# A change to a kernel

A Trainium2 kernel in Tile for eight cores. Each change is traced through the code before it is run; then its result is given, and at the end why.

## The inputs

From the reference program:

~~~python
D_MODEL = 2048
BATCH = 1
SEQ = 256
DEPTH = 1
HEAD_DIM = 128
MOBA_HEADS = 8
MOBA_BLOCK = 256
MOBA_TOPK = 3
MOBA_Q_CHUNK = 32
SB_HEADS = 8
SB_Q_BLOCK = 128
POOL_WINDOWS = (2, 4, 8, 16)
POOL_GROUPS = len(POOL_WINDOWS)
POOL_GROUP = 256
POOL_WIDTH = POOL_GROUP * POOL_GROUPS
MOBA_WIDTH = MOBA_HEADS * HEAD_DIM
SB_WIDTH = SB_HEADS * HEAD_DIM
N_BRANCH = 3
IN_WIDTH = 3 * MOBA_WIDTH + POOL_WIDTH + 3 * SB_WIDTH + N_BRANCH * D_MODEL
D_FF = -(-8 * D_MODEL // (3 * 256)) * 256
REL_BUCKETS = 32
REL_MAX_EXACT = 16
REL_MAX_DIST = 2048
EPS = 1e-6
NEG = -1e30
kernel_name = "hybrid_moba_pool_stickbreak_block"
_drawn_inputs = setup_float32
def setup_float32(seed: int = 0) -> dict:
    key = jax.random.key(0)
    ks = jax.random.split(key, 16)
    nrm = lambda k, shape, fan: jax.random.normal(k, shape, jnp.float32) * (fan ** -0.5)
    return {
        "x": jax.random.normal(ks[0], (BATCH, SEQ, D_MODEL), jnp.float32),
        "norm_mix": 1.0 + 0.02 * jax.random.normal(ks[1], (DEPTH, D_MODEL), jnp.float32),
        "norm_ffn": 1.0 + 0.02 * jax.random.normal(ks[2], (DEPTH, D_MODEL), jnp.float32),
        "w_in": nrm(ks[3], (DEPTH, D_MODEL, IN_WIDTH), D_MODEL),
        "w_pool": nrm(ks[4], (DEPTH, POOL_GROUPS, POOL_GROUP, POOL_GROUP), POOL_GROUP),
        "pool_scale": 1.0 + 0.02 * jax.random.normal(ks[5], (DEPTH, POOL_WIDTH), jnp.float32),
        "w_br_a": nrm(ks[6], (DEPTH, MOBA_WIDTH, D_MODEL), MOBA_WIDTH),
        "w_br_b": nrm(ks[7], (DEPTH, POOL_WIDTH, D_MODEL), POOL_WIDTH),
        "w_br_c": nrm(ks[8], (DEPTH, SB_WIDTH, D_MODEL), SB_WIDTH),
        "w_out": nrm(ks[9], (DEPTH, D_MODEL, D_MODEL), D_MODEL),
        "w_gate": nrm(ks[10], (DEPTH, D_MODEL, D_FF), D_MODEL),
        "w_up": nrm(ks[11], (DEPTH, D_MODEL, D_FF), D_MODEL),
        "w_down": nrm(ks[12], (DEPTH, D_FF, D_MODEL), D_FF),
        "rel_bias": 0.5 * jax.random.normal(ks[13], (MOBA_HEADS, REL_BUCKETS), jnp.float32),
        "norm_final": 1.0 + 0.02 * jax.random.normal(ks[14], (D_MODEL,), jnp.float32),
    }
def setup_float32(seed=0):
    import zlib
    import numpy as np
    out = dict(_drawn_inputs(seed))
    spreads = {}
    factors = {'norm_mix': 4.138, 'norm_ffn': 12.543, 'pool_scale': 6.064, 'norm_final': 7.749}
    for name, (base, spread) in spreads.items():
        noise = np.random.default_rng([zlib.crc32(name.encode()), seed]).standard_normal(out[name].shape)
        drawn = base * np.exp(spread * noise) if base else spread * noise
        out[name] = __import__('jax').numpy.asarray(drawn.astype(out[name].dtype))
    for name, factor in factors.items():
        out[name] = (out[name] * factor).astype(out[name].dtype)
    return out
def setup_inputs():
    return {k: jnp.asarray(v).astype(jnp.bfloat16) for k, v in setup_float32(0).items()}
~~~

## The kernel

This version passes the check below. Parts that the changes do not touch are left out, as marked.

~~~python
import math
import ml_dtypes
import numpy as np
import concourse.bass as bass
import concourse.tile as tile
from concourse import mybir
from concourse.libnrt import PhysicalAddress as PA
from concourse.libnrt import get_dma_mask_from_physical
from concourse.replica_groups import logical_to_physical_core_id
BF = mybir.dt.bfloat16
F32 = mybir.dt.float32
AF = mybir.ActivationFunctionType
ALU = mybir.AluOpType
AX = mybir.AxisListType
ET = mybir.EngineType
A8 = ("core_a", "core_b", "hbm")
GROUPS = [list(range(8))]
D = 2048
EPS = 1e-6
NEG = -1e30
SCALE = 128 ** -0.5
RD = D ** -0.5
RSQ = "abs_reciprocal_sqrt_and_small"
# ... lines 24 to 39 left out
def _bucket(d):
    n = np.maximum(d, 0)
    nf = np.maximum(n, 1).astype(np.float32)
    large = 16 + (np.log(nf / np.float32(16)) / np.float32(math.log(2048 / 16)) * 16).astype(np.int32)
    return np.where(n < 16, n, np.minimum(large, 31))
def _tables():
    dist = np.arange(384) - 127
    bias = np.zeros((34, 384), np.float32)
    ok = dist >= 0
    bias[_bucket(dist)[ok], np.arange(384)[ok]] = 1.0
    bias[32, 127] = NEG
    bias[33, ~ok] = NEG
    flags = np.zeros((8, 128, 32), np.float32)
    for c in range(8):
        fm = 1.0 if c < 4 else 0.0
        flags[c, :, 0] = fm
        flags[c, :, 1] = 1.0 - fm
        flags[c, :, 2] = -fm
        flags[c, :, 3] = fm - 1.0
        flags[c, 32, 4:6] = 1.0 - fm
        flags[c, 33, 4:6] = 1.0
        flags[c, :, 8:12] = np.arange(4) <= c // 2
        w = 2 << (c // 2)
        flags[c, :, 12] = 1.0 / w
        flags[c, :, 16:32] = w / np.minimum(np.arange(16) + (c % 2) * 128 + 1, w)
    return bias, flags
def kernel(tc, ins, outs):
    nc = tc.nc
    bf = ml_dtypes.bfloat16
    bias_np, flags_np = _tables()
    c_bias = nc.inline_tensor(bias_np.astype(bf), name="c_bias")
    c_flags = nc.inline_tensor(flags_np.reshape(1024, 32), name="c_flags")
    out = outs[0][0]
    from contextlib import ExitStack
    with ExitStack() as es:
        P = es.enter_context(tc.sbuf_pool(name="per", bufs=1))
        OV = es.enter_context(tc.sbuf_pool(name="ovl", bufs=1))
        T = es.enter_context(tc.sbuf_pool(name="tmp", bufs=2))
        ACC = es.enter_context(tc.psum_pool(name="acc", bufs=6))
        TP = es.enter_context(tc.psum_pool(name="tps", bufs=2))
        DR = es.enter_context(tc.tile_pool(name="drm", bufs=1, space=bass.MemoryType.DRAM))
        def acc(name):
            return ACC.tile([128, 512], F32, tag="acc", name=name)
        def tps(name, dt=F32):
            return TP.tile([128, 512 if dt == F32 else 1024], dt, tag="tp", name=name)
        yg = [P.tile([128, 8, 256], BF, name=f"yg{j}") for j in range(3)]
        mg = [[P.tile([128, 8, 128], BF, name=f"mg{t}{c}") for c in range(2)] for t in range(2)]
        hg = P.tile([128, 8, 2, 256], BF, name="hg")
        ssg = P.tile([128, 8, 2], F32, name="ssg")
        ag = [P.tile([128, 8, 256], BF, name=f"ag{i}") for i in range(5)]
        agh = P.tile([128, 8, 256], BF, name="agh")
        fin = [P.tile([128, 8, 256], BF, name=f"fin{t}") for t in range(2)]
        ssf = [P.tile([128, 8, 1], F32, name=f"ssf{t}") for t in range(2)]
        upeer = P.tile([128, 2, 144], F32, name="upeer")
        n_sem = 1 + 3 + 4 + 4 + 1 + 6 + 6
        shared = [
            *(y[:] for y in yg), *(m[:] for mt in mg for m in mt), hg[:], ssg[:], *(a[:] for a in ag), agh[0:64], upeer[:], *(f[:] for f in fin + ssf),
        ]
        g16 = P.tile([16, 128], BF, name="g16")
        idb = P.tile([128, 128], BF, name="idb")
        biasE = P.tile([34, 384], BF, name="biasE")
        relr = P.tile([32, 2], BF, name="relr")
        hold = P.tile([1, 1], BF, name="hold")
        pid = nc.sync.partition_id()
        pid_g = nc.gpsimd.partition_id()
        cc = es.enter_context(tc.collective(replica_groups=GROUPS, shared_outs=shared, sems=n_sem))
        es.enter_context(tc.manual_schedule(engines={ET.PE, ET.Activation, ET.DVE, ET.SP, ET.Pool}))
        sem_at = [0]
        def send(dst, src, pattern, acquire, behind=None):
            s = cc.sems[sem_at[0]]
            sem_at[0] += 1
            if behind is not None:
                nc.gpsimd.tensor_copy(hold[:], behind)
            inc = cc.remote_dma_broadcast_einops(dst, src, remote_sem=s, repeat=pattern)
            cc.wait_inc(s, inc, acquire=[acquire])
        AG = "R p f -> S p R f"
        stream = []
        def load(dst, src, ahead=2.6):
            i = nc.sync.dma_start(out=dst, in_=src)
            queued = 0.0
            for j in range(len(stream) - 1, -1, -1):
                if queued >= ahead or len(stream) - j > 7:
                    tc.add_manual_dep(
                        i.ins, stream[j][0].ins.name,
                        mybir.DependencyInfo(mybir.DependencyClass.Sync, mybir.DependencyReason.DATA),
                        reason="weights stream",
                    )
                    break
                queued += stream[j][1]
            stream.append((i, math.prod(dst.shape) * 2 / 330e3))
            return i
        xt = OV.tile([128, 2, D], BF, name="xt", offset=57344)
        wqkv = OV.tile([128, 16, 3, 256], BF, name="wqkv", offset=0)
        wgt = OV.tile([128, 16, 3, 256], BF, name="wgt", offset=24576)
        wu = OV.tile([128, 8, 256], BF, name="wu", offset=49152)
        wdn = OV.tile([128, 8, 5, 256], BF, name="wdn", offset=0)
        wgu2 = OV.tile([128, 16, 2, 448], BF, name="wgu2", offset=24576 + 4096)
        wbr = [OV.tile([128, 8, 256], BF, name=f"wbr{j}", offset=4096 * j) for j in range(3)]
        wout = OV.tile([128, 16, 256], BF, name="wout", offset=12288)
        wgu1 = OV.tile([128, 16, 2, 256], BF, name="wgu1", offset=74240)
        wdnh = OV.tile([128, 4, 256], BF, name="wdnh", offset=20480)
        wgh = OV.tile([128, 16, 2, 64], BF, name="wgh", offset=57344)
        xT = OV.tile([128, 16, 272], BF, name="xT", offset=65536)
        xh = OV.tile([128, 8, 256], BF, name="xh", offset=74240)
        obs = [OV.tile([128, 8, 256], BF, name=f"ob{t}", offset=65536 + 4096 * t) for t in range(2)]
        x_v = ins["x"][0].rearrange("(t p) d -> p t d", p=128)
        w_in = ins["w_in"][0]
        qkv_base = (pid // 4) * 4096 + (pid % 4) * 256
        w_qkv_v = w_in[:, bass.ds(qkv_base, 3072)].rearrange("(j p) (b c) -> p j b c", p=128, c=1024)[:, :, :, 0:256]
        w_u_v = w_in.rearrange("(j e p) c -> p j e c", e=2, p=128)[:, :, bass.ds(pid % 2, 1), bass.ds(3072 + (pid // 2) * 256, 256)]
        w_g_v = w_in[:, 7168:13312].rearrange("(j p) (b c) -> p j b c", p=128, c=2048)[:, :, :, bass.ds(pid * 256, 256)]
        for i in range(4):
            nc.scalar.dma_start(out=xt[:, :, 256 * i : 256 * i + 256], in_=x_v[:, :, 256 * i : 256 * i + 256])
            if i == 1:
                nc.scalar.dma_start(out=g16[:], in_=ins["norm_mix"][0].rearrange("(j p) -> j p", p=128))
        nc.gpsimd.memset(idb[:], 1.0)
        nc.gpsimd.affine_select(out=idb[:], in_=idb[:], pattern=[[-1, 128]], compare_op=ALU.is_equal, fill=0.0, base=0, channel_multiplier=1)
        load(wqkv[:, 0], w_qkv_v[:, 0], 4.5)
        load(wqkv[:, 1], w_qkv_v[:, 1], 4.5)
        flg = P.tile([128, 32], F32, name="flg")
        load(flg[:], c_flags[bass.ds(pid * 128, 128), :], 4.5)
        for k in range(2, 4):
            load(wqkv[:, k], w_qkv_v[:, k], 4.5)
        nc.scalar.dma_start(out=relr[:], in_=ins["rel_bias"].rearrange("h b -> b h"), allow_slow_non_contiguous=True)
        nc.scalar.dma_start(out=biasE[:], in_=c_bias[:, :])
        for i in range(1, 4):
            if i > 1:
                xc = slice(512 * i, 512 * i + 512)
                load(xt[:, :, xc], x_v[:, :, xc], 4.5)
            for k in range(4 * i, 4 * i + 4):
                load(wqkv[:, k], w_qkv_v[:, k], 4.5)
        nc.scalar.preload_act_table_set(RSQ)
        for i in range(2):
            load(wu[:, 4 * i : 4 * i + 4].unsqueeze(2), w_u_v[:, 4 * i : 4 * i + 4])
        wpl = P.tile([128, 2, 256], BF, name="wpl")
        load(wpl[:], ins["w_pool"][0, 0].rearrange("(c p) n -> p c n", p=128))
        psc = P.tile([128, 2], BF, name="psc")
        load(psc[:], ins["pool_scale"][0].rearrange("(c p) -> p c", p=128), 4.5)
        for b in (1, 0, 2):
            for i in range(4):
                load(wgt[:, 4 * i : 4 * i + 4, b], w_g_v[:, 4 * i : 4 * i + 4, b])
        gff = P.tile([128, 2], BF, name="gff")
        gfr = P.tile([1, 256], BF, name="gfr")
        load(gfr[:], ins["norm_final"][:].unsqueeze(0), 4.5)
        load(gff[:], ins["norm_ffn"][0].rearrange("(c p) -> p c", p=128), 4.5)
        for j, n in ((2, "w_br_b"), (0, "w_br_a"), (1, "w_br_c")):
            for i in range(2):
                load(wbr[j][:, 4 * i : 4 * i + 4], ins[n][0].rearrange("(j p) c -> p j c", p=128)[:, 4 * i : 4 * i + 4])
        w_out_v = ins["w_out"][0].rearrange("(j p) c -> p j c", p=128)
        wg_v = ins["w_gate"][0].rearrange("(j p) c -> p j c", p=128)
        wup_v = ins["w_up"][0].rearrange("(j p) c -> p j c", p=128)
        def after(i, producer):
            tc.add_manual_dep(
                i.ins, producer.ins.name,
                mybir.DependencyInfo(mybir.DependencyClass.Sync, mybir.DependencyReason.DATA),
                reason="exchange before weights",
            )
        zer = P.tile([128, 512], BF, name="zer")
        nc.vector.memset(zer[:], 0.0)
        warm = acc("warm")
        for _ in range(5):
            nc.tensor.matmul(warm[:], zer[:, 0:128], zer[:], start=True, stop=True)
        onesf = P.tile([128, 128], F32, name="onesf")
        nc.vector.memset(onesf[:], 1.0)
        onesb = P.tile([128, 1], BF, name="onesb")
        nc.vector.memset(onesb[:], 1.0)
        nc.gpsimd.memset(zer[0:1, 256:384], 1.0)
        epst = P.tile([128, 1], F32, name="epst")
        nc.vector.memset(epst[:], EPS)
        seg = P.tile([128, 384], BF, name="seg")
        nc.vector.memset(seg[:], 1.0)
        nc.vector.memset(seg[:, 128:129], 0.0)
        idf = P.tile([128, 128], F32, name="idf")
        gT = P.tile([128, 16], F32, name="gT")
        gp = tps("gp", BF)
        nc.tensor.transpose(gp[:, 0:16], g16[:], idb[0:16, 0:16])
        nc.vector.tensor_copy(gT[:], gp[:, 0:16])
        nc.vector.tensor_copy(idf[:], idb[:])
        def rstd_of(ssum, n, name):
            r = P.tile([128, n], F32, name=name)
            nc.scalar.activation(r[:], ssum, AF.Abs_reciprocal_sqrt, bias=epst[:])
            return r
        def across(r, name):
            p = tps(name + "p")
            for t in range(2):
                dg = T.tile([128, 128], F32, name="dg")
                nc.vector.tensor_scalar(dg[:], idf[:], r[:, t : t + 1], None, ALU.mult)
                nc.tensor.matmul(p[:, t * 128 : t * 128 + 128], onesf[:], dg[:], start=True, stop=True)
            b = P.tile([128, 272], F32, name=name)
            nc.vector.tensor_copy(b[:, 16:272], p[:, 0:256])
            return b
        def two(b):
            return b[:, 16:272].unsqueeze(1).to_broadcast([128, 2, 256])
        def v2(ap):
            return ap.rearrange("p (c f) -> p c f", c=2)
        def mm(o, l, r, first, last):
            nc.tensor.matmul(o, l, r, start=first, stop=last, skip_group_check=True)
        ssx = P.tile([128, 2, 4], F32, name="ssx")
        q_ps, k_ps, v_ps = acc("q"), acc("k"), acc("v")
        def turn(j):
            tp = tps("xtp", BF)
            for kk in range(2):
                k = 2 * j + kk
                for t in range(2):
                    nc.tensor.transpose(tp[:, kk * 256 + t * 128 : kk * 256 + t * 128 + 128], xt[:, t, k * 128 : k * 128 + 128], idb[:])
            for kk in range(2):
                k = 2 * j + kk
                nc.vector.tensor_scalar(xT[:, k, 16:272], tp[:, kk * 256 : kk * 256 + 256], gT[:, k : k + 1], None, ALU.mult)
        def squares(i):
            for t in range(2):
                xs = xt[:, t, 512 * i : 512 * i + 512]
                junk = T.tile([128, 512], BF, tag="jk", name=f"jk{t}")
                nc.scalar.activation(junk[:], xs, AF.Square, scale=RD, accum_out=ssx[:, t, i : i + 1])
        def qkv(j):
            for kk in range(2):
                k = 2 * j + kk
                st, sp = k == 0, k == 15
                for b, ps in ((0, q_ps), (1, k_ps)):
                    for h in range(2):
                        mm(ps[:, h * 256 : h * 256 + 256], wqkv[:, k, b, h * 128 : h * 128 + 128], xT[:, k, 16:272], st and h == 0, sp)
                for t in range(2):
                    mm(v_ps[:, t * 256 : t * 256 + 256], xT[:, k, 16 + t * 128 : 144 + t * 128], wqkv[:, k, 2, :], st and t == 0, sp)
        relT = P.tile([34, 2], BF, name="relT")
        bv = DR.tile([2, 384], BF, name="bv")
        bvs = P.tile([2, 384], BF, name="bvs")
        msk = P.tile([128, 2, 384], BF, name="msk")
        def distances():
            nc.vector.tensor_scalar(relT[0:32, :], relr[:], flg[0:32, 0:1], None, ALU.mult)
            nc.vector.tensor_copy(relT[32:34, :], flg[32:34, 4:6])
            bvp = tps("bvp")
            nc.tensor.matmul(bvp[0:2, 0:384], relT[:], biasE[:], start=True, stop=True)
            nc.scalar.copy(bvs[:], bvp[0:2, 0:384])
            nc.gpsimd.dma_start(out=bv[:], in_=bvs[:])
        def masks():
            row = bv[0:1, :]
            skew = bass.AP(tensor=row.tensor, offset=row.offset, ap=[[1, 128], [384, 2], [1, 256]])
            nc.gpsimd.dma_start(out=msk[:, :, 128:384], in_=skew)
        nc.gpsimd.memset(xT[:, :, 0:16], 0.0)
        turn(0)
        nc.tensor.matmul(warm[:], zer[:, 0:128], zer[:], start=True, stop=True)
        for j in range(8):
            if j < 7:
                turn(j + 1)
            qkv(j)
            if j == 1:
                distances()
            if j == 3:
                masks()
            ks = slice(2 * j, 2 * j + 2)
            nc.gpsimd.tensor_copy(xh[:, j : j + 1, :], xT[:, ks, 16:272][:, bass.ds(pid_g % 2, 1), :])
            if j % 2:
                squares(j // 2)
        nc.gpsimd.tensor_copy(msk[:, :, 0:128], msk[:, :, 128:256])
        xo = P.tile([128, 2, 256], BF, name="xo")
        nc.gpsimd.tensor_copy(xo[:], xt[:, :, bass.ds(pid_g * 256, 256)])
        ss2 = P.tile([128, 2], F32, name="ss2")
        nc.vector.tensor_reduce(ss2[:], ssx[:], AX.X, ALU.add)
        rstd = rstd_of(ss2[:], 2, "rstd")
        rB = across(rstd, "rB")
        qT = P.tile([128, 2, 256], BF, name="qT")
        kT = P.tile([128, 2, 256], BF, name="kT")
        vs = P.tile([128, 2, 256], BF, name="vs")
        nc.vector.tensor_tensor(qT[:], v2(q_ps[:]), two(rB), ALU.mult)
        nc.vector.tensor_tensor(kT[:, :, ::-1], v2(k_ps[:]), two(rB), ALU.mult)
        for t in range(2):
            nc.scalar.activation(vs[:, t, :], v_ps[:, t * 256 : t * 256 + 256], AF.Copy, scale=rstd[:, t : t + 1])
        nc.scalar.preload_act_table_set("natural_log_exp_and_others")
        u_ps = acc("u")
        def pool_in(ks):
            for k in ks:
                for c in range(2):
                    mm(u_ps[:, c * 256 : c * 256 + 256], wu[:, k, c * 128 : c * 128 + 128], xh[:, k, :], k == 0 and c == 0, k == 7)
        pT = P.tile([128, 2, 128], BF, name="pT")
        ul = OV.tile([128, 2, 2, 144], F32, name="ul", offset=74240 + 4096)
        nc.gpsimd.memset(ul[:, 0, :, 0:16], 0.0)
        ysend = [P.tile([128, 256], BF, name=f"ys{j}") for j in range(3)]
        def pool_sum():
            nc.vector.tensor_tensor(ul[:, 0, :, 16:144], v2(u_ps[:])[:, :, 0:128], two(rB)[:, :, 0:128], ALU.mult)
            nc.vector.tensor_tensor(ul[:, 1], v2(u_ps[:])[:, :, 112:256], two(rB)[:, :, 112:256], ALU.mult)
            s = cc.sems[sem_at[0]]
            sem_at[0] += 1
            for arm in tc.SwitchCoreId([ET.Pool], n=128):
                rank = arm.logical % 8
                to = PA.from_phys(logical_to_physical_core_id(arm.logical - rank + (rank ^ 1)))
                cc.remote_dma(
                    upeer[:], ul[:, 1 - rank % 2], remote_sem=s, pid=to.pnc, routing_id=to.rid,
                    dma_engine_mask=get_dma_mask_from_physical(arm.pa.phys, to.phys),
                )
                cc.wait_inc(s, get_dma_mask_from_physical(to.phys, arm.pa.phys).bit_count(), acquire=[upeer[:]])
            uT = OV.tile([128, 2, 144], F32, name="uT", offset=74240 + 4096 + 2304)
            nc.gpsimd.tensor_tensor(uT[:], ul[:, bass.ds(pid_g % 2, 1)].squeeze(1), upeer[:], ALU.add)
            sums = [OV.tile([128, 2, 144], F32, name=f"sum{i}", offset=74240 + 4096 + 2304 + 1152 * (i + 1)) for i in range(2)]
            cur, lo = uT, 0
            for j in range(4):
                d, new = 1 << j, sums[j % 2]
                lo += d
                on = flg[:, 8 + j : 9 + j].unsqueeze(2).to_broadcast([128, 2, 144 - lo])
                nc.gpsimd.tensor_tensor(new[:, :, lo:], cur[:, :, lo - d : 144 - d], on, ALU.mult)
                nc.gpsimd.tensor_tensor(new[:, :, lo:], new[:, :, lo:], cur[:, :, lo:], ALU.add)
                cur = new
            nc.gpsimd.tensor_tensor(cur[:, :, 16:32], cur[:, :, 16:32], flg[:, 16:32].unsqueeze(1).to_broadcast([128, 2, 16]), ALU.mult)
            yield
            nc.vector.scalar_tensor_tensor(pT[:], cur[:, :, 16:], flg[:, 12:13], uT[:, :, 16:], ALU.mult, ALU.subtract)
        def pool_y():
            yp = acc("yp")
            for o in range(2):
                for c in range(2):
                    mm(yp[:, o * 128 : o * 128 + 128], wpl[:, c, o * 128 : o * 128 + 128], pT[:, c, :], o == 0 and c == 0, c == 1)
            pscF = P.tile([128, 2], F32, name="pscF")
            nc.vector.tensor_copy(pscF[:], psc[:])
            for o in range(2):
                last_y = nc.vector.tensor_scalar(ysend[2][:, o * 128 : o * 128 + 128], yp[:, o * 128 : o * 128 + 128], pscF[:, o : o + 1], None, ALU.mult)
            send(yg[2][:], ysend[2][:], AG, yg[2][:])
            for i in range(4):
                ld = load(wout[:, 4 * i : 4 * i + 4], w_out_v[:, 4 * i : 4 * i + 4])
                if i == 0:
                    after(ld, last_y)
        fm, fs, nfm, nfs = (flg[:, i : i + 1] for i in range(4))
        parts = (slice(0, 128), slice(128, 384))
        s_ps, ab = [None, None], [None, None]
        def scores(h):
            s_ps[h] = s = acc("s")
            mm(s[:, 0:128], qT[:, h, 0:128], kT[:, h, 128:256], True, True)
            mm(s[:, 128:384], qT[:, h, 128:256], kT[:, h, :], False, True)
        def soft(h):
            zm = T.tile([128, 384], F32, name="zm")
            nc.vector.scalar_tensor_tensor(zm[:], s_ps[h][:, 0:384], SCALE, msk[:, h, :], ALU.mult, ALU.add)
            yield
            na = T.tile([128, 384], F32, name="na")
# ... lines 369 to 374 left out
            mx = T.tile([128, 2], F32, name="mx")
# ... lines 376 to 378 left out
            nb = T.tile([128, 2], F32, name="nb")
# ... lines 380 to 383 left out
            cum = T.tile([128, 384], F32, name="cum")
# ... lines 385 to 388 left out
            ssum = T.tile([128, 2], F32, name="ssum")
# ... lines 390 to 392 left out
            rs = T.tile([128, 2], F32, name="rs")
# ... lines 394 to 397 left out
            ab[h] = T.tile([128, 384], BF, name="ab")
# ... lines 399 to 401 left out
        def mix_t(h):
            tp = tps("atp", BF)
            for i in range(3):
                nc.tensor.transpose(tp[:, i * 128 : i * 128 + 128], ab[h][:, i * 128 : i * 128 + 128], idb[:])
            aT = T.tile([128, 384], BF, name="aT")
            nc.vector.tensor_copy(aT[:], tp[:, 0:384])
            return aT
        def mix_y(h, aT):
            y = acc("y")
            mm(y[:, 0:256], vs[:, 0, h * 128 : h * 128 + 128], aT[:, 0:256], True, False)
            mm(y[:, 128:256], vs[:, 1, h * 128 : h * 128 + 128], aT[:, 256:384], False, True)
            nc.scalar.copy(ysend[h][:], y[:, 0:256])
            send(yg[h][:], ysend[h][:], AG, yg[h][:])
        sg = P.tile([128, 3, 2, 256], BF, name="sg")
        gz = OV.tile([128, 3, 2, 256], F32, name="gz", offset=57344)
        g_ps = {}
        def gates(b, c, ks=range(16)):
            if c == 0 and ks[0] == 0:
                g_ps[b] = acc("g")
            for k in ks:
                mm(g_ps[b][:, c * 256 : c * 256 + 256], wgt[:, k, b, c * 128 : c * 128 + 128], xT[:, k, 16:272], k == 0 and c == 0, k == 15)
        def gates_out(b):
            nc.vector.tensor_tensor(gz[:, b], v2(g_ps[b][:]), two(rB), ALU.mult)
        pool_in(range(0, 6))
        scores(0)
        scores(1)
        both = [soft(0), soft(1)]
        for _ in range(3):
            next(both[0])
        pool_in(range(6, 8))
        for n in range(16):
            for g in list(both):
                if next(g, "end") == "end":
                    both.remove(g)
                if n == 12 and g is both[0]:
                    gates(1, 0)
                    gates(1, 1)
                    gates(0, 0)
                    gates(0, 1, range(0, 9))
                    aT0 = mix_t(0)
            if n == 4:
                pooled = pool_sum()
                next(pooled)
        gates(0, 1, range(9, 12))
        mix_y(0, aT0)
        gates(0, 1, range(12, 16))
        gates(2, 0, range(0, 2))
        aT1 = mix_t(1)
        gates(2, 0, range(2, 6))
        next(pooled, None)
        mix_y(1, aT1)
        gates(2, 0, range(6, 11))
        pool_y()
# ... lines 455 to 458 left out
        for b in (1, 0):
            nc.scalar.activation(sg[:, b], gz[:, b], AF.Sigmoid)
        g2_ps = [g_ps[2], tps("g2t")]
        def last_gate(t, ks):
            for k in ks:
                o = g2_ps[0][:, 256:384] if t == 0 else g2_ps[1][:, 0:128]
                mm(o, wgt[:, k, 2, 128:256], xT[:, k, 16 + 128 * t : 144 + 128 * t], t == 1 and k == 0, k == 15)
        last_gate(0, range(16))
        nc.vector.tensor_tensor(gz[:, 2, 0], g2_ps[0][:, 0:256], rB[:, 16:272], ALU.mult)
# ... lines 468 to 470 left out
        gfb = P.tile([128, 256], BF, name="gfb")
# ... lines 472 to 474 left out
        gffF = P.tile([128, 2], F32, name="gffF")
        nc.vector.tensor_copy(gffF[:], gff[:])
        ms = [[P.tile([128, 128], BF, name=f"ms{t}{c}") for c in range(2)] for t in range(2)]
        hs = [[P.tile([128, 128], BF, name=f"hs{t}{c}") for c in range(2)] for t in range(2)]
        h2 = P.tile([128, 2, 2, 128], BF, name="h2")
        sss = P.tile([128, 2], F32, name="sss")
        sqs = []
        halves = (slice(0, 128), slice(128, 256))
        cut = halves
        rest = [(k, b, v) for k in range(4) for b, v in ((0, wg_v), (1, wup_v))]
        def load_rest(n, producer):
            for _ in range(n):
                k, b, v = rest.pop(0)
                s = slice(4 * k, 4 * k + 4)
                ld = load(wgu1[:, s, b], v[:, s, 0:256])
                if producer is not None:
                    after(ld, producer)
        load_rest(1, None)
        for t in range(2):
# ... lines 494 to 508 left out
            tb = [T.tile([128, 2, 128], F32, tag=f"tb{c}", name=f"tb{c}") for c in range(2)]
            for c in range(2):
                for r in range(8):
                    mm(bp[c][:, 0:128], wbr[2][:, r, cut[c]], yg[2][:, r - r % 2 + t, cut[r % 2]], r == 0, r == 7)
                nc.vector.tensor_tensor(tb[c][:], v2(ac[c][:, 0:256]), sg[:, 0::2, c, ts], ALU.mult)
                if c == 0:
                    nc.vector.tensor_tensor(tb[c][:, 0], tb[c][:, 0], tb[c][:, 1], ALU.add)
            for c in range(2):
                if c == 1:
                    nc.vector.tensor_tensor(tb[c][:, 0], tb[c][:, 0], tb[c][:, 1], ALU.add)
                nc.vector.tensor_tensor(tb[c][:, 1], bp[c][:, 0:128], sg[:, 1, c, ts], ALU.mult)
                done = nc.vector.tensor_tensor(ms[t][c][:], tb[c][:, 0], tb[c][:, 1], ALU.add)
                send(mg[t][c][:], ms[t][c][:], AG, mg[t][c][:])
                if (t, c) == (0, 1):
                    load_rest(2, done)
        for t in range(2):
            h_ps = [acc("h") for c in range(2)]
            for c in range(2):
                mm(h_ps[c][:, 0:128], xo[:, t, cut[c]], idb[:], True, False)
            sq = T.tile([128, 2, 128], BF, tag="sq", name="sq")
            for c, odd in ((0, 0), (0, 1), (1, 0), (1, 1)) if t == 0 else ((0, 0), (1, 0), (0, 1), (1, 1)):
                o = h_ps[c][:, 0:128]
                for k in range(odd, 16, 2):
                    mm(o, wout[:, k, cut[c]], mg[t][odd][:, k // 2, :], False, k == 15)
                if not odd:
                    continue
                done = nc.vector.tensor_scalar(hs[t][c][:], o, gffF[:, c : c + 1], None, ALU.mult)
                send(hg[:, :, t, cut[c]], hs[t][c][:], AG, hg[:, :, t, cut[c]])
                nc.scalar.activation(sq[:, c, :], o, AF.Square, scale=RD)
                nc.scalar.copy(h2[:, c, t, :], o)
                if t == 0:
# ... lines 540 to 550 left out
        gu_ps = {}
        def ffn_mm(tiles, hv, ks):
            for k in ks:
                for i in tiles:
# ... lines 555 to 566 left out
        def ffn_out(i):
            ps = gu_ps[i]
            gzf = T.tile([128, 256], F32, tag="gz", name="fgz")
            nc.vector.tensor_tensor(gzf[:], ps[:, 0:256], rB2[:, 16:272], ALU.mult)
            sl = T.tile([128, 256], BF, name="fsl")
            nc.scalar.activation(sl[:], gzf[:], AF.Silu)
            uz = T.tile([128, 256], BF, name="fuz")
            nc.vector.tensor_tensor(uz[:], ps[:, 256:512], rB2[:, 16:272], ALU.mult)
            a = T.tile([128, 256], BF, name="fa")
# ... lines 576 to 595 left out
        for ks in (range(8, 12), range(12, 16)):
            for t in range(2):
                ffn_mm((0, 1), t, ks)
        st2 = P.tile([128, 2], F32, name="st2")
# ... lines 600 to 606 left out
        ps = acc("gu")
        def half_mm(ks):
            for k in ks:
                nc.tensor.matmul(
                    v2(ps[:, 0:256]), wgh[:, k].rearrange("p b c -> p (b c)"),
                    hg[:, k // 2, :, (k % 2) * 128 : (k % 2) * 128 + 128], start=k == 0, stop=k == 15,
                )
# ... lines 614 to 620 left out
        gzf = T.tile([128, 256], F32, tag="gz", name="fgz")
        nc.vector.tensor_tensor(gzf[0:64, :], ps[0:64, 0:256], rB2[0:64, 16:272], ALU.mult)
        sl = T.tile([128, 256], BF, name="fsl")
        nc.scalar.activation(sl[0:64, :], gzf[0:64, :], AF.Silu)
        uz = T.tile([128, 256], BF, name="fuz")
        nc.vector.tensor_tensor(uz[0:64, :], ps[64:128, 0:256], rB2[64:128, 16:272], ALU.mult)
        a = T.tile([128, 256], BF, name="fa")
# ... lines 628 to 632 left out
        nc.scalar.preload_act_table_set(RSQ)
        def residual(d_ps, t, cs):
            for c in range(2):
                lo, hi = max(cs.start, 128 * c), min(cs.stop, 128 * c + 128)
                if lo < hi:
                    mm(d_ps[:, lo - cs.start : hi - cs.start], h2[:, c, t, :], idb[:, lo - 128 * c : hi - 128 * c], lo == cs.start, False)
        def down(d_ps, t, cs, tiles, rs=range(8)):
            o = d_ps[:, 0 : cs.stop - cs.start]
            for i in tiles:
                if i == 5:
                    for r in range(4):
                        mm(o, agh[:, 2 * r, halves[t]], wdnh[:, r, cs], False, r == 3)
                else:
                    for r in rs:
                        mm(o, ag[i][:, r, halves[t]], wdn[:, r, i, cs], False, False)
        rows = (slice(0, 64), slice(64, 128))
        fss = [P.tile([128, 1], F32, name=f"fss{t}") for t in range(2)]
        fsd = [P.tile([128, 256], BF, name=f"fsd{t}") for t in range(2)]
        def ship(t):
            def squares():
                junk = T.tile([128, 256], F32, tag="f1k", name="fjk")
                nc.scalar.activation(junk[:], d[t][:, 0:256], AF.Square, scale=RD, accum_out=fss[t][:])
# ... lines 655 to 680 left out
        def final_rstd(t):
            sf = P.tile([128, 1], F32, name=f"sf{t}")
            nc.vector.tensor_reduce(sf[:], ssf[t][:].rearrange("p r o -> p o r"), AX.X, ALU.add)
            rf.append(rstd_of(sf[:], 1, f"rf{t}"))
# ... lines 685 to 695 left out
~~~

## The check

Each version is built for the chip and then run in the instruction-level simulator with its race detector on. The run must end, and the outputs must be finite and agree with the reference within bounds. A version can fail by a data race, a semaphore race, a deadlock, NaN or inf, wrong values, a read of memory that it has not written, or a refusal by the build. The simulator fills memory that was never written with NaN and refuses most reads of bytes that still belong to an earlier tile. Tile gives a tile its slot at its first write; tiles of one tag take their slots in the order in which the code first writes them, while other ready work may be reordered; a deadlock over slots is found when the kernel is built. The race detector takes semaphore waits and drains, with what follows from them, as order. Queue order serves between TensorE's matmuls and transposes, except in the row-tile case below; on another engine it does not order a compute instruction's write after an earlier compute instruction's read, whatever the distance. It also counts as data races, when nothing orders them, two engines on one PSUM bank and 32-partition quadrant, reads included; two matmuls from different row tiles of one tiling mode into one bank and quadrant; and two Pool instructions in which different Q7 cores both read or both write the same 16 partitions, the cores being counted from each operand's start partition. A wait on an engine's compute instruction covers its earlier compute instructions. Most reads of SBUF or PSUM bytes last written under another tensor's name are refused, padding included.

## Change 1, to the kernel above

~~~diff
--- before.py
+++ after.py
@@ -61,7 +61,10 @@
         flags[c, :, 8:12] = np.arange(4) <= c // 2
         w = 2 << (c // 2)
         flags[c, :, 12] = 1.0 / w
-        flags[c, :, 16:32] = w / np.minimum(np.arange(16) + (c % 2) * 128 + 1, w)
+        flags[c, :, 13] = w
+        flags[c, :, 14] = -np.minimum(np.arange(128) + 1, w)
+        flags[c, :, 15] = -w
+        flags[c, :, 16:32] = 1.0 / np.minimum(np.arange(16) + 1, w)
     return bias, flags
 def kernel(tc, ins, outs):
     nc = tc.nc
@@ -90,7 +93,7 @@
         agh = P.tile([128, 8, 256], BF, name="agh")
         fin = [P.tile([128, 8, 256], BF, name=f"fin{t}") for t in range(2)]
         ssf = [P.tile([128, 8, 1], F32, name=f"ssf{t}") for t in range(2)]
-        upeer = P.tile([128, 2, 144], F32, name="upeer")
+        upeer = P.tile([128, 2, 128], BF, name="upeer")
         n_sem = 1 + 3 + 4 + 4 + 1 + 6 + 6
         shared = [
             *(y[:] for y in yg), *(m[:] for mt in mg for m in mt), hg[:], ssg[:], *(a[:] for a in ag), agh[0:64], upeer[:], *(f[:] for f in fin + ssf),
@@ -102,7 +105,6 @@
         hold = P.tile([1, 1], BF, name="hold")
         pid = nc.sync.partition_id()
         pid_g = nc.gpsimd.partition_id()
-        cc = es.enter_context(tc.collective(replica_groups=GROUPS, shared_outs=shared, sems=n_sem))
         es.enter_context(tc.manual_schedule(engines={ET.PE, ET.Activation, ET.DVE, ET.SP, ET.Pool}))
         sem_at = [0]
         def send(dst, src, pattern, acquire, behind=None):
@@ -128,7 +130,7 @@
                 queued += stream[j][1]
             stream.append((i, math.prod(dst.shape) * 2 / 330e3))
             return i
-        xt = OV.tile([128, 2, D], BF, name="xt", offset=57344)
+        xr = OV.tile([128, 16, 256], BF, name="xr", offset=57344)
         wqkv = OV.tile([128, 16, 3, 256], BF, name="wqkv", offset=0)
         wgt = OV.tile([128, 16, 3, 256], BF, name="wgt", offset=24576)
         wu = OV.tile([128, 8, 256], BF, name="wu", offset=49152)
@@ -142,32 +144,37 @@
         xT = OV.tile([128, 16, 272], BF, name="xT", offset=65536)
         xh = OV.tile([128, 8, 256], BF, name="xh", offset=74240)
         obs = [OV.tile([128, 8, 256], BF, name=f"ob{t}", offset=65536 + 4096 * t) for t in range(2)]
-        x_v = ins["x"][0].rearrange("(t p) d -> p t d", p=128)
         w_in = ins["w_in"][0]
         qkv_base = (pid // 4) * 4096 + (pid % 4) * 256
         w_qkv_v = w_in[:, bass.ds(qkv_base, 3072)].rearrange("(j p) (b c) -> p j b c", p=128, c=1024)[:, :, :, 0:256]
         w_u_v = w_in.rearrange("(j e p) c -> p j e c", e=2, p=128)[:, :, bass.ds(pid % 2, 1), bass.ds(3072 + (pid // 2) * 256, 256)]
         w_g_v = w_in[:, 7168:13312].rearrange("(j p) (b c) -> p j b c", p=128, c=2048)[:, :, :, bass.ds(pid * 256, 256)]
-        for i in range(4):
-            nc.scalar.dma_start(out=xt[:, :, 256 * i : 256 * i + 256], in_=x_v[:, :, 256 * i : 256 * i + 256])
-            if i == 1:
-                nc.scalar.dma_start(out=g16[:], in_=ins["norm_mix"][0].rearrange("(j p) -> j p", p=128))
+        def after(i, producer):
+            tc.add_manual_dep(
+                i.ins, producer.ins.name,
+                mybir.DependencyInfo(mybir.DependencyClass.Sync, mybir.DependencyReason.DATA),
+                reason="order of the transfers",
+            )
+        def x_in(i):
+            return nc.scalar.dma_start_transpose(out=xr[:, 4 * i : 4 * i + 4, :], in_=ins["x"][0][:, 512 * i : 512 * i + 512])
+        x_in(0)
+        nc.scalar.dma_start(out=g16[:], in_=ins["norm_mix"][0].rearrange("(j p) -> j p", p=128))
         nc.gpsimd.memset(idb[:], 1.0)
         nc.gpsimd.affine_select(out=idb[:], in_=idb[:], pattern=[[-1, 128]], compare_op=ALU.is_equal, fill=0.0, base=0, channel_multiplier=1)
-        load(wqkv[:, 0], w_qkv_v[:, 0], 4.5)
-        load(wqkv[:, 1], w_qkv_v[:, 1], 4.5)
+        x_in(1)
         flg = P.tile([128, 32], F32, name="flg")
-        load(flg[:], c_flags[bass.ds(pid * 128, 128), :], 4.5)
-        for k in range(2, 4):
-            load(wqkv[:, k], w_qkv_v[:, k], 4.5)
+        ws = []
+        for k in range(16):
+            ws.append(load(wqkv[:, k], w_qkv_v[:, k], 4.5))
+            if k == 2:
+                load(flg[:], c_flags[bass.ds(pid * 128, 128), :], 4.5)
+        after(x_in(2), ws[1])
         nc.scalar.dma_start(out=relr[:], in_=ins["rel_bias"].rearrange("h b -> b h"), allow_slow_non_contiguous=True)
         nc.scalar.dma_start(out=biasE[:], in_=c_bias[:, :])
-        for i in range(1, 4):
-            if i > 1:
-                xc = slice(512 * i, 512 * i + 512)
-                load(xt[:, :, xc], x_v[:, :, xc], 4.5)
-            for k in range(4 * i, 4 * i + 4):
-                load(wqkv[:, k], w_qkv_v[:, k], 4.5)
+        after(x_in(3), ws[4])
+        dist = P.tile([128, 256], F32, name="dist")
+        nc.gpsimd.iota(dist[:], pattern=[[1, 256]], base=0, channel_multiplier=-1, allow_small_or_imprecise_dtypes=True)
+        cc = es.enter_context(tc.collective(replica_groups=GROUPS, shared_outs=shared, sems=n_sem))
         nc.scalar.preload_act_table_set(RSQ)
         for i in range(2):
             load(wu[:, 4 * i : 4 * i + 4].unsqueeze(2), w_u_v[:, 4 * i : 4 * i + 4])
@@ -188,12 +195,6 @@
         w_out_v = ins["w_out"][0].rearrange("(j p) c -> p j c", p=128)
         wg_v = ins["w_gate"][0].rearrange("(j p) c -> p j c", p=128)
         wup_v = ins["w_up"][0].rearrange("(j p) c -> p j c", p=128)
-        def after(i, producer):
-            tc.add_manual_dep(
-                i.ins, producer.ins.name,
-                mybir.DependencyInfo(mybir.DependencyClass.Sync, mybir.DependencyReason.DATA),
-                reason="exchange before weights",
-            )
         zer = P.tile([128, 512], BF, name="zer")
         nc.vector.memset(zer[:], 0.0)
         warm = acc("warm")
@@ -204,6 +205,8 @@
         onesb = P.tile([128, 1], BF, name="onesb")
         nc.vector.memset(onesb[:], 1.0)
         nc.gpsimd.memset(zer[0:1, 256:384], 1.0)
+        onesq = P.tile([128, 128], BF, name="onesq")
+        nc.vector.memset(onesq[:], 1.0)
         epst = P.tile([128, 1], F32, name="epst")
         nc.vector.memset(epst[:], EPS)
         seg = P.tile([128, 384], BF, name="seg")
@@ -234,22 +237,25 @@
             return ap.rearrange("p (c f) -> p c f", c=2)
         def mm(o, l, r, first, last):
             nc.tensor.matmul(o, l, r, start=first, stop=last, skip_group_check=True)
-        ssx = P.tile([128, 2, 4], F32, name="ssx")
         q_ps, k_ps, v_ps = acc("q"), acc("k"), acc("v")
-        def turn(j):
-            tp = tps("xtp", BF)
-            for kk in range(2):
-                k = 2 * j + kk
-                for t in range(2):
-                    nc.tensor.transpose(tp[:, kk * 256 + t * 128 : kk * 256 + t * 128 + 128], xt[:, t, k * 128 : k * 128 + 128], idb[:])
-            for kk in range(2):
-                k = 2 * j + kk
-                nc.vector.tensor_scalar(xT[:, k, 16:272], tp[:, kk * 256 : kk * 256 + 256], gT[:, k : k + 1], None, ALU.mult)
+        sqx = []
+        def gain(i):
+            for k in range(4 * i, 4 * i + 4):
+                nc.vector.tensor_scalar(xT[:, k, 16:272], xr[:, k, :], gT[:, k : k + 1], None, ALU.mult)
         def squares(i):
-            for t in range(2):
-                xs = xt[:, t, 512 * i : 512 * i + 512]
-                junk = T.tile([128, 512], BF, tag="jk", name=f"jk{t}")
-                nc.scalar.activation(junk[:], xs, AF.Square, scale=RD, accum_out=ssx[:, t, i : i + 1])
+            sq = T.tile([128, 4, 256], BF, tag="sqx", name="sqx")
+            nc.scalar.activation(sq[:], xr[:, 4 * i : 4 * i + 4, :], AF.Square, scale=RD)
+            sqx.append(sq)
+        def add_squares(i):
+            sq = sqx[i]
+            n = P.tile([128, 2, 256], F32, name=f"sqn{i}")
+            nc.vector.tensor_tensor(n[:], sq[:, 0:2, :], sq[:, 2:4, :], ALU.add)
+            if i:
+                m = P.tile([128, 2, 256], BF if i == 3 else F32, name=f"sqt{i}")
+                nc.vector.tensor_tensor(m[:], sums[0][:], n[:], ALU.add)
+                n = m
+            sums[:] = [n]
+        sums = []
         def qkv(j):
             for kk in range(2):
                 k = 2 * j + kk
@@ -274,28 +280,43 @@
             row = bv[0:1, :]
             skew = bass.AP(tensor=row.tensor, offset=row.offset, ap=[[1, 128], [384, 2], [1, 256]])
             nc.gpsimd.dma_start(out=msk[:, :, 128:384], in_=skew)
-        nc.gpsimd.memset(xT[:, :, 0:16], 0.0)
-        turn(0)
+        gain(0)
         nc.tensor.matmul(warm[:], zer[:, 0:128], zer[:], start=True, stop=True)
-        for j in range(8):
-            if j < 7:
-                turn(j + 1)
-            qkv(j)
-            if j == 1:
+        band = P.tile([128, 256], F32, name="band")
+        nc.vector.tensor_scalar(band[:], dist[:], flg[:, 13:14], None, ALU.is_lt)
+        nc.gpsimd.affine_select(out=band[:], in_=band[:], pattern=[[1, 256]], compare_op=ALU.is_ge, fill=0.0, base=0, channel_multiplier=-1)
+        bands = [P.tile([128, 256 - 128 * t], BF, name=f"band{t}") for t in range(2)]
+        for i in range(4):
+            for j in (2 * i, 2 * i + 1):
+                qkv(j)
+                ks = slice(2 * j, 2 * j + 2)
+                nc.gpsimd.tensor_copy(xh[:, j : j + 1, :], xT[:, ks, 16:272][:, bass.ds(pid_g % 2, 1), :])
+            if i < 3:
+                gain(i + 1)
+            if i == 0:
                 distances()
-            if j == 3:
+            if i == 2:
                 masks()
-            ks = slice(2 * j, 2 * j + 2)
-            nc.gpsimd.tensor_copy(xh[:, j : j + 1, :], xT[:, ks, 16:272][:, bass.ds(pid_g % 2, 1), :])
-            if j % 2:
-                squares(j // 2)
+            squares(i)
+            if i:
+                add_squares(i - 1)
+                if i == 1:
+                    for t in range(2):
+                        nc.vector.scalar_tensor_tensor(bands[t][:, 0:128], idb[:], flg[:, 14 + t : 15 + t], band[:, 0:128], ALU.mult, ALU.add)
+                    nc.vector.tensor_copy(bands[0][:, 128:256], band[:, 128:256])
+        add_squares(3)
         nc.gpsimd.tensor_copy(msk[:, :, 0:128], msk[:, :, 128:256])
         xo = P.tile([128, 2, 256], BF, name="xo")
-        nc.gpsimd.tensor_copy(xo[:], xt[:, :, bass.ds(pid_g * 256, 256)])
-        ss2 = P.tile([128, 2], F32, name="ss2")
-        nc.vector.tensor_reduce(ss2[:], ssx[:], AX.X, ALU.add)
-        rstd = rstd_of(ss2[:], 2, "rstd")
-        rB = across(rstd, "rB")
+        nc.gpsimd.tensor_copy(xo[:], xr[:, bass.ds(pid_g * 2, 2), :])
+        rp, rq = tps("rp"), tps("rq")
+        for e in range(2):
+            nc.tensor.matmul(rp[:, 0:256], onesq[:], sums[0][:, e, :], start=e == 0, stop=e == 1)
+        for t in range(2):
+            for e in range(2):
+                mm(rq[:, t : t + 1], sums[0][:, e, t * 128 : t * 128 + 128], onesb[:], t + e == 0, e == 1)
+        rB = P.tile([128, 272], F32, name="rB")
+        nc.scalar.activation(rB[:, 16:272], rp[:, 0:256], AF.Abs_reciprocal_sqrt, bias=epst[:])
+        rstd = rstd_of(rq[:, 0:2], 2, "rstd")
         qT = P.tile([128, 2, 256], BF, name="qT")
         kT = P.tile([128, 2, 256], BF, name="kT")
         vs = P.tile([128, 2, 256], BF, name="vs")
@@ -307,15 +328,23 @@
         u_ps = acc("u")
         def pool_in(ks):
             for k in ks:
-                for c in range(2):
-                    mm(u_ps[:, c * 256 : c * 256 + 256], wu[:, k, c * 128 : c * 128 + 128], xh[:, k, :], k == 0 and c == 0, k == 7)
+                for t in range(2):
+                    mm(u_ps[:, t * 256 : t * 256 + 256], xh[:, k, t * 128 : t * 128 + 128], wu[:, k, :], k == 0 and t == 0, k == 7)
         pT = P.tile([128, 2, 128], BF, name="pT")
-        ul = OV.tile([128, 2, 2, 144], F32, name="ul", offset=74240 + 4096)
-        nc.gpsimd.memset(ul[:, 0, :, 0:16], 0.0)
+        us = P.tile([128, 2, 256], BF, name="us")
+        ul = P.tile([128, 2, 2, 128], BF, name="ul")
         ysend = [P.tile([128, 256], BF, name=f"ys{j}") for j in range(3)]
+        def pool_in_out():
+            for t in range(2):
+                nc.scalar.activation(us[:, t, :], u_ps[:, t * 256 : t * 256 + 256], AF.Copy, scale=rstd[:, t : t + 1])
         def pool_sum():
-            nc.vector.tensor_tensor(ul[:, 0, :, 16:144], v2(u_ps[:])[:, :, 0:128], two(rB)[:, :, 0:128], ALU.mult)
-            nc.vector.tensor_tensor(ul[:, 1], v2(u_ps[:])[:, :, 112:256], two(rB)[:, :, 112:256], ALU.mult)
+            pb = acc("pb")
+            for c in range(2):
+                cs = slice(c * 128, c * 128 + 128)
+                mm(pb[:, c * 256 : c * 256 + 256], us[:, 0, cs], bands[0][:], c == 0, False)
+                mm(pb[:, c * 256 + 128 : c * 256 + 256], us[:, 1, cs], bands[1][:], False, True)
+            nc.scalar.activation(ul[:].rearrange("p h c t -> p c h t"), pb[:].rearrange("p (c h t) -> p c h t", c=2, h=2), AF.Copy, scale=flg[:, 12:13])
+            nc.vector.tensor_tensor(ul[:, 0, :, 0:16], v2(pb[:])[:, :, 0:16], flg[:, 16:32].unsqueeze(1).to_broadcast([128, 2, 16]), ALU.mult)
             s = cc.sems[sem_at[0]]
             sem_at[0] += 1
             for arm in tc.SwitchCoreId([ET.Pool], n=128):
@@ -326,20 +355,7 @@
                     dma_engine_mask=get_dma_mask_from_physical(arm.pa.phys, to.phys),
                 )
                 cc.wait_inc(s, get_dma_mask_from_physical(to.phys, arm.pa.phys).bit_count(), acquire=[upeer[:]])
-            uT = OV.tile([128, 2, 144], F32, name="uT", offset=74240 + 4096 + 2304)
-            nc.gpsimd.tensor_tensor(uT[:], ul[:, bass.ds(pid_g % 2, 1)].squeeze(1), upeer[:], ALU.add)
-            sums = [OV.tile([128, 2, 144], F32, name=f"sum{i}", offset=74240 + 4096 + 2304 + 1152 * (i + 1)) for i in range(2)]
-            cur, lo = uT, 0
-            for j in range(4):
-                d, new = 1 << j, sums[j % 2]
-                lo += d
-                on = flg[:, 8 + j : 9 + j].unsqueeze(2).to_broadcast([128, 2, 144 - lo])
-                nc.gpsimd.tensor_tensor(new[:, :, lo:], cur[:, :, lo - d : 144 - d], on, ALU.mult)
-                nc.gpsimd.tensor_tensor(new[:, :, lo:], new[:, :, lo:], cur[:, :, lo:], ALU.add)
-                cur = new
-            nc.gpsimd.tensor_tensor(cur[:, :, 16:32], cur[:, :, 16:32], flg[:, 16:32].unsqueeze(1).to_broadcast([128, 2, 16]), ALU.mult)
-            yield
-            nc.vector.scalar_tensor_tensor(pT[:], cur[:, :, 16:], flg[:, 12:13], uT[:, :, 16:], ALU.mult, ALU.subtract)
+            nc.gpsimd.tensor_tensor(pT[:], ul[:, bass.ds(pid_g % 2, 1)].squeeze(1), upeer[:], ALU.add)
         def pool_y():
             yp = acc("yp")
             for o in range(2):
@@ -435,20 +451,19 @@
                     both.remove(g)
                 if n == 12 and g is both[0]:
                     gates(1, 0)
+                    pool_sum()
                     gates(1, 1)
                     gates(0, 0)
                     gates(0, 1, range(0, 9))
                     aT0 = mix_t(0)
             if n == 4:
-                pooled = pool_sum()
-                next(pooled)
+                pool_in_out()
         gates(0, 1, range(9, 12))
         mix_y(0, aT0)
         gates(0, 1, range(12, 16))
         gates(2, 0, range(0, 2))
         aT1 = mix_t(1)
         gates(2, 0, range(2, 6))
-        next(pooled, None)
         mix_y(1, aT1)
         gates(2, 0, range(6, 11))
         pool_y()
@@ -524,7 +539,7 @@
         for t in range(2):
             h_ps = [acc("h") for c in range(2)]
             for c in range(2):
-                mm(h_ps[c][:, 0:128], xo[:, t, cut[c]], idb[:], True, False)
+                mm(h_ps[c][:, 0:128], idb[:], xo[:, c, halves[t]], True, False)
             sq = T.tile([128, 2, 128], BF, tag="sq", name="sq")
             for c, odd in ((0, 0), (0, 1), (1, 0), (1, 1)) if t == 0 else ((0, 0), (1, 0), (0, 1), (1, 1)):
                 o = h_ps[c][:, 0:128]
~~~

### Trace

1. The diff in order.
   - `_tables`: columns 13, 14 and 15 are new, and 16:32 becomes 1/min.
   - `upeer` goes from [128,2,144] F32 to [128,2,128] BF. `tc.collective` is entered later.
   - `xt` becomes `xr` [128,16,256] at OV 57344, filled by four transposing DMAs on the Activation queue. Two of these get an `after`.
   - `dist`, `onesq`, `band`, `bands`, `sqn0..3` and `sqt1..3` are new in `P`. Tag `sqx` is new in `T`, and tag `jk` goes.
   - `turn` becomes `gain`. The row statistics move to `rp` and `rq` of tag `tp`.
   - `pool_in` swaps its operands. `us` and `ul` are in `P`, and `pb` is of tag `acc`. The Pool window sums and the `xT[:, :, 0:16]` memset go.
   - `xo` is read as the moving operand in the h seed.

2. Transposes. `x_in(i)` writes `xr[:, 4i:4i+4, :]` from x[256, 512], so `xr[p, k, t]` = x[t, 128k+p]. The dtype is bf16, the destination is SBUF, and the issuer is Activation (HWDGE). All four are on one stream, so the two-stream corruption in the Trainium skill's page "DMA: Bandwidth & Descriptors" does not arise among them. The remote DMAs that carry data come much later, behind data that depends on `xr`.

3. Can the `after` calls form a cycle? `x_in(2)` waits for `ws[1]` and `x_in(3)` for `ws[4]`. Both are SP loads whose throttling depends only on earlier SP loads. No traced dependency leads from these SP loads back to `x_in(2)` or `x_in(3)`, so they form no cycle.

4. Squares. `squares(0)` and `squares(1)` fill both `sqx` slots. `squares(2)` needs the reader `add_squares(0)`, emitted at i=1. `squares(3)` needs `add_squares(1)`, emitted at i=2. The last, `add_squares(3)`, makes `sqt3` in BF. `sums = []` is bound before the first call, and `sums[:] = [n]` rebinds nothing. Four chunks of four k fold to e=0,1, so all 16 k are counted.

5. `rp`: the ones matrix times `sums[0][:, e]` with start e==0 gives the sum over partitions on every row, for 256 tokens. `rq`: at t=0,e=0 start clears the bank, and e=1 adds. At t=1,e=0 there is no start and the bit of column 1 is clear, so it overwrites, then e=1 adds. Both operands are BF. Tag `tp` has two slots, and `gp` and `bvp` have readers emitted earlier. This part is sound.

6. Band arithmetic. `dist[s,t]` = t-s, and `band` is 1 for 0 <= t-s < w. `bands[0]` has 1-min(s+1,w) on its diagonal. Columns 0..15 are multiplied by 1/min(t+1,w), which leaves exactly -x. From t=15 on, min is w and column 12 gives -x as well. `bands[1]` has 1-w on its diagonal. `bands[0][:, 128:256]` carries the tail across the boundary. All values are small integers, exact in bf16.

7. Operands of the pool branch. `u_ps` is now tokens by channels, and `us` takes the per-token `rstd`. In `pb`, c=0 starts. c=1 finds its bits clear and overwrites, and the `bands[1]` matmuls add on columns 128:256 of each half. The row split by `pid % 2` is linear, so the two partials add. Rank r sends `ul[:, 1 - r%2]` and adds `upeer` to `ul[:, r%2]`. Shapes agree at [128,2,128] BF. Activation writes `ul`, then VectorE rewrites 16 columns. These overlap and are tracked, as is the shared read of bank `pb`. The values hold.

8. Slots of `acc` (6): warm, q, k, v, u, s, s, g1, pb, g0, y, g2, y, yp. At `pb` the live tiles are g1 and at most u, s, s. At `yp` they are g1, g0, g2 with the y tiles and `pb` having readers already emitted, so one of six is free. `gates_out` is called in lines left out.

9. Residual: `xo[:, c, halves[t]]` is features by tokens with k = 2*pid+c. The identity as stationary operand gives features by tokens, as the wout matmuls do. The left margin of `xT` is no longer written, and every printed read starts at column 16 or later. `gz` and `wgh` overlay `xr` after its last reader `xo`.

10. Space, per partition. Is the growth small? `sqn0..3` are 4 × 2048 = 8192, and `sqt1..3` are 2048+2048+1024 = 5120. `dist` and `band` are 2048, `bands` 768, `onesq` 256, `us` and `ul` 2048. Off come 640 for `upeer` and 40 for `ssx`, `ss2`. `P` grows by 17752. `T` gains 2 × 2048 and loses 2 × 1024 (`jk`), a growth of 2048. The total is 19800 bytes. The old `ul`, `uT` and sums lay in OV under `wgu1`, so dropping them returns nothing.

11. The whole. OV ends at 74240 + 16384 = 90624 (`wgu1`).
    - `P`, shared buffers: yg 12288, mg 8192, hg 8192, ag 20480, agh 4096, fin 8192, ssg+ssf 128, upeer 512. Subtotal 62080.
    - `P`, g16 to idf and gT: g16, idb and biasE 1280; flg, wpl and gfr 1664; zer, onesf, seg and idf 2816; gT 64. Subtotal 67904.
    - `P`, bvs, msk, xo and qT/kT/vs: 6400. rB and rB2: 2176. us, ul, pT and ysend: 4096. sg and gfb: 3584. ms, hs, h2 and fsd: 4096. Subtotal 88256.
    - `P`, new statistics and bands: 13312 + 2816 + 256. `P` is about 104640.
    - `T`, one buffer: sqx 2048, dg 512, zm/na/cum 4608, ab and aT 1536, tb0/tb1 2048, sq 512, gz 1024, fsl/fuz/fa 1536, fjk 1024. That is 14848, doubled 29696.

    The sum is 224960, small tiles and unseen ones not counted.

12. Against the limit. The Trainium skill's SBUF page gives 224 KiB active less 16 KiB of descriptor scratch, about 208 KiB. By the same count the passing version is about 205160, which fits, and the new one is about 11968 over. Could tags share? `sqn{i}` and `sqt{i}` are distinct names in a bufs=1 pool, and the code passes `tag=` where it wants sharing (`jk`, `gz`, `sq`). They therefore take separate space. With the pools as written, only a smaller scratch reservation would make room, and no printed line asks for one.

13. Weighing. Arithmetic, accumulation flags, slots and exchange all close. The riskiest access otherwise is the `upeer` read, closed by `acquire=[upeer[:]]`. The one fault found is space: about 12 KB too much before any instruction runs. The forecast is a build refusal for lack of SBUF, with doubt only about how much the builder reserves.

Verdict before the run: the build refuses it (chance of passing: 36 in 100).

### Result

The version was refused by the build.

~~~text
ValueError: Not enough space for pool "tmp" with 29.25 kb per partition, max_allocated=0 in MemoryType.SB. There was 16.5625 kb per partition left
Pool allocated at kernel.py:96
~~~

## Trying a fix

Steps 10 to 12 found this: pool "tmp" (`T`) needs 29.25 kb, 16.5625 kb remain, so 12.6875 kb must be freed. `sqn0..3`, `sqt1..3`, `dist` and `band` hold 15 kb; OV bytes 78336 to 90624 and 53248 to 57344 can hold them early.

~~~diff
--- before.py
+++ after.py
@@ -173,5 +173,5 @@
         nc.scalar.dma_start(out=biasE[:], in_=c_bias[:, :])
         after(x_in(3), ws[4])
-        dist = P.tile([128, 256], F32, name="dist")
+        dist = OV.tile([128, 256], F32, name="dist", offset=53248)
         nc.gpsimd.iota(dist[:], pattern=[[1, 256]], base=0, channel_multiplier=-1, allow_small_or_imprecise_dtypes=True)
         cc = es.enter_context(tc.collective(replica_groups=GROUPS, shared_outs=shared, sems=n_sem))
@@ -249,8 +249,8 @@
         def add_squares(i):
             sq = sqx[i]
-            n = P.tile([128, 2, 256], F32, name=f"sqn{i}")
+            n = OV.tile([128, 2, 256], F32, name=f"sqn{i}", offset=78336 + 2048 * i)
             nc.vector.tensor_tensor(n[:], sq[:, 0:2, :], sq[:, 2:4, :], ALU.add)
             if i:
-                m = P.tile([128, 2, 256], BF if i == 3 else F32, name=f"sqt{i}")
+                m = OV.tile([128, 2, 256], BF if i == 3 else F32, name=f"sqt{i}", offset=55296 if i == 3 else 84480 + 2048 * i)
                 nc.vector.tensor_tensor(m[:], sums[0][:], n[:], ALU.add)
                 n = m
@@ -283,5 +283,5 @@
         gain(0)
         nc.tensor.matmul(warm[:], zer[:, 0:128], zer[:], start=True, stop=True)
-        band = P.tile([128, 256], F32, name="band")
+        band = OV.tile([128, 256], F32, name="band", offset=54272)
         nc.vector.tensor_scalar(band[:], dist[:], flg[:, 13:14], None, ALU.is_lt)
         nc.gpsimd.affine_select(out=band[:], in_=band[:], pattern=[[1, 256]], compare_op=ALU.is_ge, fill=0.0, base=0, channel_multiplier=-1)
~~~

`P` gives up 15360 bytes against 12992 short, leaving 2368, and OV still ends at 90624. The placed tiles are disjoint from `wu`, `xr` and `xh` and from each other. Only the later `wgu2` and `wgu1` reuse their bytes, and those first writes wait for the last early reads, so no cycle appears. What remains is a fault the refusal hid, in the transposes, the later collective entry or the values. Chance of passing: 77 in 100.

The patched version passed the check.

The pass confirms that the pools fit with the nine tiles in `OV`; it was not run on a chip. The patch cures the fault and gives up no part of the change. It leaves `sqx` in `T`. Alternating the `sqn` offsets, as `78336 + 2048 * (i % 2)`, would leave room for `sqx` in `OV` too. No single move was tested alone. That `wgu2` is written later rests on left-out lines.

## Why change 1 failed

In a `bufs=1` pool every differently named tile without a shared tag or an `offset=` keeps its own space, so `sqn{i}` and `sqt{i}` stack up in `P` for the whole kernel. By the trace's growth of 19800 less the message's shortfall of 12992, the passing kernel fitted with roughly 6800 bytes spare. A tile placed by offset in `OV` costs nothing while it stays below the end of `wgu1`; for the same reason, dropping the old `ul`, `uT` and sums there freed nothing.

On a chip. The build refuses this version, so no program exists and nothing reaches a chip.

The trace in hindsight. Step 11 decided it, with step 10's growth of 19800.

Step 11's 29696 for `T` left out small tiles, as it said: `mx`, `nb`, `ssum` and `rs`, padded to 32 bytes and doubled, are 256, which gives the message's 29952. Step 12's "about 11968 over" compares with 12992 by the message. The remaining 768 are small or unseen tiles in `P` and any difference in the limit.

The result settles step 12's doubts: same-tag sharing does not rescue the `sqn` and `sqt` names, and no smaller reservation made room. The patched version passing the check supports, as far as the check reaches, steps 2 to 9, step 4's two `sqx` slots of `T` included, since it keeps them. Step 8 leaned on left-out `gates_out` calls.

To carry over. When a change adds loop-named tiles to a `bufs=1` pool or a large tag to a `bufs=2` pool, add up every pool in bytes. Count nothing as freed for tiles dropped from an overlay that another tile still spans.
